# A change to a kernel

A Trainium2 kernel in raw Bass. Each change is traced through the code before it is run; then its result is given, and at the end why.

## The inputs

From the reference program:

~~~python
D_MODEL = 1024
BATCH = 1
SEQ = 512
DEPTH = 2
GRID_W = 64
CTX_LEN = 256
N_MIXERS = 2
GLA_HEADS = 4
GLA_DK = D_MODEL // 2
GLA_DV = D_MODEL
GLA_HEAD_K = GLA_DK // GLA_HEADS
GLA_HEAD_V = GLA_DV // GLA_HEADS
GLA_GATE_RANK = 16
GLA_TAU = 16.0
GLA_CHUNK = 64
LRU_WIDTH = D_MODEL
LRU_BLOCKS = 4
LRU_BLOCK = LRU_WIDTH // LRU_BLOCKS
LRU_C = 8.0
CONV_W = 4
CONV_LEFT = 2
FFN_HIDDEN = -(-8 * D_MODEL // (3 * 256)) * 256
EPS = 1e-6
kernel_name = "hybrid_gla_rglru_prefix_dit"
_drawn_inputs = setup_inputs
def setup_inputs(seed: int = 0) -> dict:
    key = jax.random.key(seed)
    ks = list(jax.random.split(key, 32))
    n_gla = (DEPTH + 1) // 2
    n_lru = DEPTH // 2
    D = D_MODEL
    nrm = lambda k, shape, s: jax.random.normal(k, shape, jnp.float32) * s
    u_a = jax.random.uniform(ks[21], (n_lru, 2, LRU_WIDTH), jnp.float32, 0.9, 0.999)
    s_root = u_a ** (1.0 / LRU_C)
    return {
        'x': nrm(ks[0], (BATCH, SEQ, D), 1.0),
        'c': nrm(ks[1], (BATCH, D), 1.0),
        'ctx': nrm(ks[2], (BATCH, CTX_LEN, D), 1.0),
        'c_ctx': nrm(ks[3], (D,), 1.0),
        'norm_mix_g': 1.0 + nrm(ks[4], (DEPTH, D), 0.1),
        'norm_ffn_g': 1.0 + nrm(ks[5], (DEPTH, D), 0.1),
        'w_mod': nrm(ks[6], (DEPTH, D, 6 * D), D ** -0.5),
        'b_mod': nrm(ks[7], (DEPTH, 6 * D), 0.02),
        'gla_w_in': nrm(ks[8], (n_gla, D, 2 * GLA_DK + 2 * GLA_DV), D ** -0.5),
        'gla_gate_w1': nrm(ks[9], (n_gla, 2, D, GLA_GATE_RANK), D ** -0.5),
        'gla_gate_w2': nrm(ks[10], (n_gla, 2, GLA_GATE_RANK, GLA_DK), GLA_GATE_RANK ** -0.5),
        'gla_gate_b': nrm(ks[11], (n_gla, 2, GLA_DK), 0.5),
        'gla_head_norm_g': 1.0 + nrm(ks[12], (n_gla, GLA_HEAD_V), 0.1),
        'gla_w_out': nrm(ks[13], (n_gla, GLA_DV, D), GLA_DV ** -0.5),
        'lru_w_in': nrm(ks[14], (n_lru, D, 2 * LRU_WIDTH), D ** -0.5),
        'lru_conv_w': nrm(ks[15], (n_lru, CONV_W, LRU_WIDTH), CONV_W ** -0.5),
        'lru_conv_b': nrm(ks[16], (n_lru, LRU_WIDTH), 0.02),
        'lru_gate_a_w': nrm(ks[17], (n_lru, 2, LRU_BLOCKS, LRU_BLOCK, LRU_BLOCK), LRU_BLOCK ** -0.5),
        'lru_gate_a_b': nrm(ks[18], (n_lru, 2, LRU_WIDTH), 0.1),
        'lru_gate_x_w': nrm(ks[19], (n_lru, 2, LRU_BLOCKS, LRU_BLOCK, LRU_BLOCK), LRU_BLOCK ** -0.5),
        'lru_gate_x_b': nrm(ks[20], (n_lru, 2, LRU_WIDTH), 0.1),
        'lru_lambda': jnp.log(s_root) - jnp.log1p(-s_root),
        'lru_w_out': nrm(ks[22], (n_lru, LRU_WIDTH, D), LRU_WIDTH ** -0.5),
        'ffn_w1': nrm(ks[23], (DEPTH, D, FFN_HIDDEN), D ** -0.5),
        'ffn_w3': nrm(ks[24], (DEPTH, D, FFN_HIDDEN), D ** -0.5),
        'ffn_w2': nrm(ks[25], (DEPTH, FFN_HIDDEN, D), FFN_HIDDEN ** -0.5),
        'final_norm_g': 1.0 + nrm(ks[26], (D,), 0.1),
    }
def setup_inputs(seed=0):
    import zlib
    import numpy as np
    out = dict(_drawn_inputs(seed))
    spreads = {}
    factors = {'lru_gate_a_b': 4.921}
    for name, (base, spread) in spreads.items():
        noise = np.random.default_rng([zlib.crc32(name.encode()), seed]).standard_normal(out[name].shape)
        drawn = base * np.exp(spread * noise) if base else spread * noise
        out[name] = __import__('jax').numpy.asarray(drawn.astype(out[name].dtype))
    for name, factor in factors.items():
        out[name] = (out[name] * factor).astype(out[name].dtype)
    return out
~~~

## The kernel

This version passes the check below. Parts that the changes do not touch are left out, as marked.

~~~python
from contextlib import ExitStack, contextmanager
import concourse.bass as bass
from concourse import mybir
P = 128
F32 = mybir.dt.float32
F32R = mybir.dt.float32r
BF16 = mybir.dt.bfloat16
I32 = mybir.dt.int32
ALU = mybir.AluOpType
ACT = mybir.ActivationFunctionType
LAT, CTX = 512, 256
TOK = LAT + CTX
D = 1024
KT = D // P
HEADS = 4
CHUNK = 64
NCH = TOK // CHUNK
TT = TOK // P
TAU = 16.0
RANK = 16
EPS = 1e-6
GRID_W = 64
ROWS = LAT // GRID_W
FFN = 2816
FT = FFN // P
FFN_PARTS = [(0, 8), (8, 8), (16, 6)]
CONV_W = 4
LRU_C = 8.0
DK_SCALE = float(P) ** -0.5
BOTH = [(0, 0, LAT), (1, LAT, CTX)]
ONLY_LAT = [(0, 0, LAT)]
Q_TURN = 0
Q_STAT = [[4, 58], [0, 0]]
Q_T = 5
Q_HEAD = 6
PER_HEAD = 10
Q_NORM = Q_HEAD + HEADS * PER_HEAD
Q_G = Q_NORM + HEADS
# ... lines 39 to 41 left out
FFN_DUOS = sum(n + 4 for _, n in FFN_PARTS)
Q_STAT[1][0] = Q_FFN0 + FFN_DUOS
Q_LRU = Q_STAT[1][0] + 1
PER_BLOCK = 6
# ... lines 46 to 48 left out
Q_FINAL = Q_FFN1 + FFN_DUOS
C_GATE1 = 0
C_HEAD = 1
C_G = C_HEAD + 2 * HEADS
C_OUT0 = C_G + 4
C_FFN0 = C_OUT0 + 4
C_LRU = C_FFN0 + FFN_DUOS
C_OUT1 = C_LRU + 12
C_FFN1 = C_OUT1 + 4
CHUNKS = C_FFN1 + FFN_DUOS
assert (CHUNKS - 1) % 2 == 0
SEC_FIRST = [1, 0]
SEC_HEAD = 2
V_BMOD, V_NMIX, V_NFFN = 0, 96, 112
V_C, V_GB, V_HN, V_CW, V_CB, V_BA, V_BX, V_LAM, V_END = 0, 16, 24, 26, 58, 66, 82, 98, 114
class Steps:
    def __init__(self, eng, sem):
        self.eng, self.sem, self.base, self.k, self.i, self.per = eng, sem, 0, 0, 0, 0
    def mark(self, ins):
        ins.then_inc(self.sem, 1)
        self.k += 1
    def wait(self):
        self.eng.wait_ge(self.sem, self.base + self.i * self.per + self.k)
    def link(self, ins):
        self.mark(ins)
        self.wait()
    @contextmanager
    def loop(self, n, per):
        self.base, self.k, self.per = self.base + self.k, 0, per
        with self.eng.Fori(0, n) as i:
            self.i = i
            yield i
        assert self.k == per, (self.k, per)
        self.base, self.k, self.i, self.per = self.base + n * per, 0, 0, 0
def build(nc, x, c, ctx_in, c_ctx, norm_mix_g, norm_ffn_g, w_mod, b_mod, gla_w_in, gla_gate_w1, gla_gate_w2,
# ... lines 84 to 86 left out
    with es:
        at = [-(-nc.sbuf_base // 64) * 64]
        def region(nbytes):
            start = at[0]
            at[0] += -(-nbytes // 32) * 32
            assert at[0] <= nc.sbuf_usable_end, at[0]
            return start
        def place(name, shape, dt, offset):
            return nc.alloc_sbuf_tensor_at(name, shape, dt, offset=offset)
        KB = 1024
        X_AT, A_AT, H_AT = region(24 * KB), region(48 * KB), region(48 * KB)
        W_AT, M_AT, T_AT = region(48 * KB), region(8 * KB), region(24 * KB)
        def small(name, shape, dt=F32):
            n = 2 if dt == BF16 else 4
            for s in shape[1:]:
                n *= s
            return place(name, shape, dt, region(n))
# ... lines 104 to 119 left out
        o_all = place("o_all", [P, 8, TOK], F32, H_AT)
# ... lines 121 to 133 left out
        silu_g = [place(f"silu_g{b}", [P, 2, TOK], F32, T_AT + 18 * KB - 6 * KB * b) for b in range(2)]
        o_rinv = place("o_rinv", [P, HEADS, TOK], F32, H_AT + 24 * KB)
        gate = place("gate", [P, 2, TOK], F32, T_AT)
        hid = place("hid", [P, 2, TOK], F32, T_AT + 6 * KB)
        GAP = 2
        UW = LAT + GAP + CTX
# ... lines 140 to 142 left out
        U_AT = H_AT + 44 * KB
# ... lines 144 to 146 left out
        u_pad = place("u_pad", [P, 2, UW + 4], F32, T_AT + 12 * KB)
        UP_END = T_AT + 12 * KB + 2 * 4 * (UW + 4)
# ... lines 149 to 158 left out
        vec = small("vec", [P, 2, P])
# ... lines 160 to 168 left out
        duo_psum = [es.enter_context(nc.psum_tensor(f"duo{b}", [P, 3, 512], F32)) for b in range(2)]
        vec_psum = es.enter_context(nc.psum_tensor("vec_psum", [P, 512], F32))
        mod_psum = es.enter_context(nc.psum_tensor("mod_psum", [P, 512], F32))
        def sem(name):
            return es.enter_context(nc.semaphore(name))
# ... lines 174 to 178 left out
        hi_ready, lo_ready = sem("hi_ready"), sem("lo_ready")
# ... lines 180 to 183 left out
        duo_moved = [sem(f"duo_moved{b}") for b in range(2)]
        act_step, dve_step = sem("act_step"), sem("dve_step")
        squared, summed, scaled, hi_split, a_ready = (sem("squared"), sem("summed"), sem("scaled"),
                                                      sem("hi_split"), sem("a_ready"))
        z_logged, cum_ready, exps_ready = sem("z_logged"), sem("cum_ready"), sem("exps_ready")
        o_squared, o_summed, rinv_ready, gated = (sem("o_squared"), sem("o_summed"), sem("rinv_ready"),
                                                  sem("gated"))
        hid_ready = sem("hid_ready")
        conv_done, u_ready, sig_done, tanh_done, a_sq, factor, root, scanned, lruc_ready = (
            sem("conv_done"), sem("u_ready"), sem("sig_done"), sem("tanh_done"), sem("a_sq"), sem("factor"),
            sem("root"), sem("scanned"), sem("lruc_ready"))
        u_rounded = sem("u_rounded")
        y_rooted, final_g_loaded, stored = sem("y_rooted"), sem("final_g_loaded"), sem("stored")
        l_exp, l_w = sem("l_exp"), sem("l_w")
        def duo(q):
            return duo_psum[q % 2]
        def state_psum(q, s):
            if s < 4:
                return duo(par(q))[:, s % 2, (s // 2) * 256:(s // 2) * 256 + 256]
            return duo(par(q))[:, 2, 0:256] if s == 4 else vec_psum[:, 0:256]
        def half(i):
            if isinstance(i, tuple):
                base, per, reg = i
                assert per % 2 == 0
                return base // 2 + (per // 2) * reg
            return i // 2
        def whole(i):
            return i[0] + i[1] * i[2] if isinstance(i, tuple) else i
        def plus(i, k):
            return (i[0] + k, i[1], i[2]) if isinstance(i, tuple) else i + k
        def par(i):
            return (i[0] if isinstance(i, tuple) else i) % 2
        def wait_done(eng, q):
            eng.wait_ge(duo_done, whole(q) + 1)
        def wait_moved(eng, q):
            eng.wait_ge(duo_moved[par(q)], half(q) + 1)
        def moved(ins, q):
            ins.then_inc(duo_moved[par(q)], 1)
        NPREP = {(0, 0): 0, (0, 1): 1, (1, 0): 2, (1, 1): 3}
        A_READY = {}
        order = [("prep", 0, 0), ("out", 0), ("prep", 0, 1), ("prep", 1, 0), ("out", 1), ("prep", 1, 1)]
        for n, key in enumerate(order):
            A_READY[key] = 8 * n
        block = es.enter_context(nc.Block())
        @block.sync
        def _(sp):
            def raw_free(ch):
                n = whole(ch)
                if isinstance(ch, tuple) or ch >= 2:
                    sp.wait_ge(lo_ready, n - 1)
            def load(ch, first, second):
                raw_free(ch)
                for dst, src in (first, second):
                    sp.dma_start(dst, src).then_inc(raw_loaded[par(ch)], 16)
            def columns(ch, w, col, rows=8):
                r = raw[par(ch)]
                v = w.rearrange("(k p) n -> p k n", p=P)
                m = rows // 2
                load(ch, (r[:, 0:m], v[:, 0:m, bass.ds(col, 256)]), (r[:, m:rows], v[:, m:rows, bass.ds(col, 256)]))
            def mod_pieces(u, layer, col):
                v = w_mod[layer].rearrange("(k p) n -> p k n", p=P)
                for p in range(8):
                    sp.wait_ge(mod_used, whole(u) + p + 1)
                    sp.dma_start(mod_ring[p % 2][:], v[:, :, bass.ds(col + p * P, P)]).then_inc(mod_loaded[p % 2], 16)
            def rows(dst, src):
                sp.dma_start(dst, src).then_inc(vec_loaded, 16)
            r0, r1 = vec_rows[:, 0], vec_rows[:, 1]
            rows(r0[V_BMOD:V_BMOD + 96], b_mod.rearrange("l (m p) -> (l m) p", p=P))
# ... lines 252 to 255 left out
            rows(r1[V_GB:V_GB + 8], gla_gate_b.rearrange("j d (m p) -> (j d m) p", p=P))
            rows(r1[V_HN:V_HN + 2], gla_head_norm_g.rearrange("j (m p) -> (j m) p", p=P))
            rows(r1[V_CW:V_CW + 32], lru_conv_w.rearrange("j w (m p) -> (j w m) p", p=P))
            rows(r1[V_CB:V_CB + 8], lru_conv_b.rearrange("j (m p) -> (j m) p", p=P))
            rows(r1[V_BA:V_BA + 16], lru_gate_a_b.rearrange("j d (m p) -> (j d m) p", p=P))
            rows(r1[V_BX:V_BX + 16], lru_gate_x_b.rearrange("j d (m p) -> (j d m) p", p=P))
            rows(r1[V_LAM:V_LAM + 16], lru_lambda.rearrange("j d (m p) -> (j d m) p", p=P))
            sp.dma_start(x_rows[:, 0:4], x[0].rearrange("(t p) n -> p t n", p=P)).then_inc(x_loaded, 16)
            sp.dma_start(x_rows[:, 4:6], ctx_in[0].rearrange("(t p) n -> p t n", p=P)).then_inc(x_loaded, 16)
            for b, sec in enumerate(SEC_FIRST):
                sp.dma_start(mod_first[b][:], w_mod[0].rearrange("(k p) n -> p k n", p=P)[:, :, sec * D:(sec + 1) * D]
                             ).then_inc(first_loaded[b], 16)
            sp.wait_ge(pads_made, 1)
            g1 = gla_gate_w1[0].rearrange("d (k p) r -> d p k r", p=P)
            load(C_GATE1, (raw[0][:, :, 0:RANK], g1[0]), (raw[0][:, :, 32:32 + RANK], g1[1]))
            qk = gla_w_in[0, :, 0:2 * LAT].rearrange("(k p) (s n) -> p k s n", p=P, s=2)
            sp.wait_ge(gate2_zeroed, 1)
            with sp.Fori(0, HEADS) as h:
                ch = (C_HEAD, 2, h)
                r = raw[par(ch)]
                load(ch, (r[:, :, 0:P], qk[:, :, 0, bass.ds(h * P, P)]), (r[:, :, P:2 * P], qk[:, :, 1, bass.ds(h * P, P)]))
                columns(plus(ch, 1), gla_w_in[0], 2 * LAT + 256 * h)
                sp.wait_ge(duo_done, Q_HEAD - 5 + PER_HEAD * h)
                for d in range(2):
                    sp.dma_start(gate2[32 * d:32 * d + RANK, d], gla_gate_w2[0, d, :, bass.ds(h * P, P)]
# ... lines 281 to 285 left out
            def out_loads(c0, w):
                with sp.Fori(0, 2) as i:
                    for b in range(2):
                        columns((c0 + b, 2, i), w, 512 * i + 256 * b)
# ... lines 290 to 322 left out
            ffn_loads(1)
            sp.wait_ge(mod_used, 2 + 8 * 10)
            sp.dma_start(final_g[:], final_norm_g.partition_broadcast(P)).then_inc(final_g_loaded, 16)
            y_dram = out[0].rearrange("(t p) n -> t p n", p=P)
            for t in range(4):
                wait_moved(sp, Q_FINAL + t)
                sp.dma_start(y_dram[t], y_rows[t][:]).then_inc(stored, 16)
            sp.wait_ge(stored, 64)
        @block.gpsimd
        def _(pool):
            pool.memset(raw[0][:, :, 0:P], 0.0).then_inc(pads_made, 1)
            pool.memset(ident[:], 0.0)
            pool.memset(ones[:], 1.0)
            pool.memset(mask[:], 1.0)
            pool.memset(resets[:], 1.0)
            pool.memset(zero[:], 0.0)
            pool.memset(eps[:], EPS).then_inc(pads_made, 1)
            pool.wait_ge(pads_made, 2)
            pool.memset(resets[:, :, 0:1], 0.0)
            pool.affine_select(out=ident[:], in_=ident[:], compare_op=ALU.not_equal, fill=1.0, base=0,
                               pattern=[[-1, P]], channel_multiplier=1)
            pool.affine_select(out=mask[:, 0], in_=mask[:, 0], compare_op=ALU.is_ge, fill=0.0, base=0,
                               pattern=[[1, P]], channel_multiplier=-1)
            pool.affine_select(out=mask[:, 1], in_=mask[:, 1], compare_op=ALU.is_ge, fill=0.0, base=0,
                               pattern=[[-1, P]], channel_multiplier=1).then_inc(pads_made, 1)
            pool.wait_ge(pads_made, 3)
            pool.memset(mask[0:CHUNK, 0, CHUNK:P], 0.0)
            pool.memset(mask[CHUNK:P, 1, 0:CHUNK], 0.0).then_inc(consts_made, 1)
            def low(ch, cols=256):
                b = par(ch)
                pool.wait_ge(hi_ready, whole(ch) + 1)
                pool.tensor_tensor(w_lo[b][:, :, 0:cols], raw[b][:, :, 0:cols],
                                   w_hi[b][:, :, 0:cols].bitcast(F32), ALU.subtract).then_inc(lo_ready, 1)
            low(C_GATE1, P)
            with pool.Fori(0, (CHUNKS - 1) // 2) as i:
                for b in range(2):
                    low((1 + b, 2, i))
        @block.tensor
        def _(pe):
            def duo_wait(q):
                if isinstance(q, tuple) or q >= 2:
                    pe.wait_ge(duo_moved[par(q)], half(q))
            def chunk_wait(ch):
                pe.wait_ge(hi_ready, whole(ch) + 1)
                pe.wait_ge(lo_ready, whole(ch) + 1)
            def tile_out(ps, t, part, n):
                return ps[:, t, 0:n] if part == 0 else ps[:, 2, t * CTX:t * CTX + n]
            def tile_pair(ch, q, parts, act_hi, act_lo, rows=8, ready=None, pieces=None, cols=(0, 1), k0=0):
# ... lines 371 to 390 left out
                return mm
            def a_wait(key):
                return lambda k: pe.wait_ge(a_ready, A_READY[key] + k + 1)
            def mod_piece(u, p):
                if p == 0:
                    pe.wait_ge(mod_ready, whole(section_of(u)))
                pe.wait_ge(mod_loaded[p % 2], 16 * (half(plus(u, p)) + 1))
                for k in range(KT):
                    mm = pe.matmul(mod_psum[:, 2 * p:2 * p + 2], mod_ring[p % 2][:, k], cs[:, k], start=k == 0,
                                   stop=k == KT - 1, skip_group_check=True)
                mm.then_inc(mod_used, 1)
            def section_of(u):
                return (2 + u[0] // 8, 1, u[2])
            def rms_sum(q, parts, src, ready, n):
                pe.wait_ge(ready, n)
                duo_wait(q)
                for part, s, w in parts:
                    mm = pe.matmul(tile_out(duo(q), 0, part, w), ones[:], src[:, s:s + w], start=True, stop=True)
                mm.then_inc(duo_done, 1)
# ... lines 410 to 434 left out
            rms_sum(Q_STAT[0][0], BOTH, sqsum, summed, 8)
            tile_pair(C_GATE1, Q_T, BOTH, a_hi, a_lo, ready=a_wait(("prep", 0, 0)), cols=(0,)).then_inc(duo_done, 1)
            wait_moved(pe, Q_T)
            with pe.Fori(0, HEADS) as h:
# ... lines 439 to 512 left out
            with pe.Fori(0, 2) as i:
                for b in range(2):
                    tile_pair((C_G + b, 2, i), (Q_G + b, 2, i), BOTH, a_hi, a_lo).then_inc(duo_done, 1)
            def project_out(layer, parts):
                c0, q0 = (C_OUT0, Q_OUT0) if layer == 0 else (C_OUT1, Q_OUT1)
                with pe.Fori(0, 2) as i:
                    for b in range(2):
                        tile_pair((c0 + b, 2, i), (q0 + b, 2, i), parts, a_hi, a_lo,
                                  ready=a_wait(("out", layer)) if b == 0 else None).then_inc(duo_done, 1)
            def ffn(layer, parts):
# ... lines 523 to 525 left out
                for part, (first, n) in enumerate(FFN_PARTS):
                    with pe.Fori(0, n // 2) as i:
                        piece = (lambda p: mod_piece((8 * HEADS, 8, i), p)) if layer == 0 and part == 0 else None
                        tile_pair((ch, 2, i), (q, 2, i), parts, a_hi, a_lo, ready=a_wait(("prep", layer, 1)),
                                  pieces=piece).then_inc(duo_done, 1)
                        tile_pair((ch + 1, 2, i), (q + 1, 2, i), parts, a_hi, a_lo).then_inc(duo_done, 1)
                    ch, q, hb = ch + n, q + n, hb + n // 2
                    with pe.Fori(0, 2) as i:
                        for b in range(2):
                            rd = (lambda k: pe.wait_ge(hid_ready, hb - n // 2 + k // 2 + 1) if k % 2 == 0 else None)
                            tile_pair((ch + b, 2, i), (q + b, 2, i), parts, h_hi, h_lo, rows=n,
                                      ready=rd if b == 0 else None).then_inc(duo_done, 1)
# ... lines 538 to 541 left out
            with pe.Fori(0, 2) as i:
                for b in range(2):
                    q0, ch = (Q_LRU + 6 * b, 12, i), (C_LRU + 3 * b, 6, i)
                    tile_pair(ch, q0, BOTH, a_hi, a_lo, ready=a_wait(("prep", 1, 0)) if b == 0 else None,
                              pieces=(lambda p: mod_piece((8 * HEADS + 32, 8, i), p)) if b == 0 else None
                              ).then_inc(duo_done, 1)
# ... lines 548 to 564 left out
        def _(act):
            steps = Steps(act, act_step)
            def high(ch, q_before, cols=256):
                if not isinstance(ch, tuple) and ch >= CHUNKS:
                    return
                b = par(ch)
                act.wait_ge(raw_loaded[b], 32 * (half(ch) + 1))
                if q_before is not None:
                    wait_done(act, q_before)
                act.activation(w_hi[b][:, :, 0:cols], raw[b][:, :, 0:cols], ACT.Copy).then_inc(hi_ready, 1)
            def part_psum(q, part):
                ps = duo(par(q))
                return ps[:, 0:2, :] if part == 0 else ps[:, 2, :].rearrange("p (t n) -> p t n", t=2)
            def tile_psum(q, t, part):
                ps = duo(par(q))
                return ps[:, t, :] if part == 0 else ps[:, 2, t * CTX:(t + 1) * CTX]
            def prep(layer, which, parts, q_resid):
                n = 2 * layer + which
                width = parts[-1][1] + parts[-1][2]
                for m in range(KT):
                    if q_resid is not None:
                        wait_moved(act, q_resid + m // 2)
                    if m >= 2:
                        act.wait_ge(summed, 8 * n + m - 1)
                    act.activation(sq[m % 2][:, 0:width], xres[:, m, 0:width], ACT.Square).then_inc(squared, 1)
                q = Q_STAT[layer][which]
                wait_done(act, q)
                for part, s, w in parts:
                    ins = act.activation(rinv[:, s:s + w], tile_psum(q, 0, part), ACT.Sqrt, bias=eps[:, 0:1],
                                         scale=1.0 / D)
                    if part == parts[-1][0]:
                        moved(ins, q)
                sec = 6 * layer + 3 * which
                if n == 0:
                    act.wait_ge(mod_ready, 2)
                for m in range(KT):
                    act.wait_ge(scaled, 8 * n + m + 1)
                    for part, s, w in parts:
                        dst, src = a_hi[:, m, s:s + w], normed[m % 2][:, s:s + w]
                        if part == 0 and (layer, which) == (1, 0):
                            dst = dst.rearrange("p (c r) -> p r c", r=ROWS)
                            src = src.rearrange("p (r c) -> p r c", r=ROWS)
                        ins = act.activation(dst, src, ACT.Identity, bias=mod[:, sec, m, part:part + 1])
                    ins.then_inc(hi_split, 1)
            act.wait_ge(vec_ready, 1)
            act.activation(cs[:].rearrange("p k v -> p v k"), vec[:, 1, V_C:V_C + 16].rearrange("p (v k) -> p v k", v=2),
                           ACT.Silu).then_inc(cs_ready, 1)
            act.wait_ge(l_w, 1)
            act.activation(lw[:, 0], lw[:, 3], ACT.Exp, scale=-1.0).then_inc(l_exp, 1)
# ... lines 614 to 628 left out
            with steps.loop(HEADS, 10) as h:
# ... lines 630 to 649 left out
                ch = (C_HEAD, 2, h)
                high(plus(ch, 2), plus(q0, 1))
                act.wait_ge(exps_ready, h + 1)
                wait_done(act, plus(q0, 2))
                moved(act.activation(v_tok[:].rearrange("p t n -> p (t n)"),
                                     duo(par(q0))[:].rearrange("p b n -> p (b n)"), ACT.Copy), plus(q0, 2))
                high(plus(ch, 3), plus(q0, 2))
                wait_done(act, plus(q0, 3))
                moved(act.activation(k_tok[:].rearrange("p t n -> p (t n)"),
                                     duo(par(plus(q0, 3)))[:].rearrange("p b n -> p (b n)"), ACT.Copy), plus(q0, 3))
                qo = plus(q0, 9)
                wait_done(act, qo)
                src = duo(par(qo))[:].rearrange("p b (t v n) -> p v (b t) n", t=2, v=2)
                steps.mark(act.activation(o_all[:, bass.ds(2 * h, 1)].rearrange("p o (t n) -> p (o t) n", n=P), src[:, 0],
                                          ACT.Copy))
                moved(act.activation(o_all[:, bass.ds(2 * h + 1, 1)].rearrange("p o (t n) -> p (o t) n", n=P), src[:, 1],
                                     ACT.Copy), qo)
            wait_moved(act, Q_HEAD + HEADS * PER_HEAD - 1)
            for h in range(HEADS):
                if h >= 2:
                    act.wait_ge(o_summed, h - 1)
                act.activation(o_sq[h % 2][:], o_all[:, 2 * h:2 * h + 2], ACT.Square).then_inc(o_squared, 1)
            for h in range(HEADS):
                wait_done(act, Q_NORM + h)
                for part, s, n in BOTH:
                    ins = act.activation(o_rinv[:, h, s:s + n], tile_psum(Q_NORM + h, 0, part), ACT.Sqrt,
                                         bias=eps[:, 0:1], scale=1.0 / 256)
                    if part:
                        moved(ins, Q_NORM + h)
            with steps.loop(2, 2) as i:
                for b in range(2):
                    q = (Q_G + b, 2, i)
                    wait_done(act, q)
                    act.wait_ge(gated, 2 * i + b) if b == 1 else act.wait_ge(gated, 2 * i)
                    steps.mark(act.activation(silu_g[b][:, :, 0:LAT], part_psum(q, 0), ACT.Silu))
                    moved(act.activation(silu_g[b][:, :, LAT:TOK], part_psum(q, 1), ACT.Silu), q)
                    high((C_G + b + 2, 2, i), q)
            def split_out(layer, parts):
                src = o_all if layer == 0 else lru_o
                width = parts[-1][1] + parts[-1][2]
                last = Q_OUT0 - 1 if layer == 0 else Q_OUT1 - 1
                wait_done(act, last)
                if layer == 0:
                    act.wait_ge(gated, 4)
                else:
                    act.wait_ge(scanned, 4)
                n = 8 * (1 if layer == 0 else 4)
                for m in range(KT):
                    act.activation(a_hi[:, m, 0:width], src[:, m, 0:width], ACT.Copy).then_inc(hi_split, 1)
                c0, q0 = (C_OUT0, Q_OUT0) if layer == 0 else (C_OUT1, Q_OUT1)
                with act.Fori(0, 2) as i:
                    for b in range(2):
                        high((c0 + 2 + b, 2, i), (q0 + b, 2, i))
            def ffn(layer, parts):
                ch, q = (C_FFN0, Q_FFN0) if layer == 0 else (C_FFN1, Q_FFN1)
                for part, (first, n) in enumerate(FFN_PARTS):
                    with act.Fori(0, n // 2) as i:
                        wait_done(act, (q, 2, i))
                        if part or layer:
                            act.wait_ge(duo_moved[(q + 1) % 2], half((q + 1, 2, i)))
                        else:
                            act.wait_ge(duo_moved[(q + 1) % 2], half((q + 1, 2, i)))
                        for k, s, w in parts:
                            ins = act.activation(gate[:, :, s:s + w], part_psum(q, k), ACT.Silu)
                            if k == parts[-1][0]:
                                moved(ins, q)
                        high((ch + 2, 2, i), (q, 2, i))
                        high((ch + 3, 2, i), (q + 1, 2, i))
                    ch, q = ch + n, q + n
                    last = layer == 1 and part == len(FFN_PARTS) - 1
                    if last:
                        for b in range(2):
                            high(ch + 2 + b, q + b)
                    else:
                        with act.Fori(0, 2) as i:
                            for b in range(2):
                                high((ch + 2 + b, 2, i), (q + b, 2, i))
                    ch, q = ch + 4, q + 4
            split_out(0, BOTH)
            prep(0, 1, BOTH, Q_OUT0)
            ffn(0, BOTH)
            prep(1, 0, BOTH, Q_FFN0 + FFN_DUOS - 4)
            with steps.loop(2, 44) as i:
                for b in range(2):
                    q0, ch, n = (Q_LRU + 6 * b, 12, i), (C_LRU + 3 * b, 6, i), 2 * i + b
                    wait_done(act, q0)
                    act.wait_ge(conv_done, n)
                    steps.mark(act.activation(u_pad[:, :, 2:2 + LAT], part_psum(q0, 0), ACT.Copy))
                    moved(act.activation(u_pad[:, :, 2 + LAT + GAP:2 + UW], part_psum(q0, 1), ACT.Copy), q0)
                    act.wait_ge(gates_loaded, 32 * n + 32)
                    high(plus(ch, 2), q0)
                    act.wait_ge(conv_done, n + 1)
                    act.wait_ge(scanned, n)
                    steps.mark(act.activation(u_hi[:, :, 0:LAT], u_conv[:, :, 0:LAT], ACT.Copy))
                    act.activation(u_hi[:, :, LAT:TOK], u_conv[:, :, LAT + GAP:UW], ACT.Copy).then_inc(u_rounded, 1)
                    wait_done(act, plus(q0, 1))
                    moved(act.activation(lru_y[:], part_psum(plus(q0, 1), 0), ACT.Gelu_apprx_tanh), plus(q0, 1))
                    high(plus(ch, 3), plus(q0, 1))
                    for gi in range(4):
                        q = plus(q0, 2 + gi)
                        col = (V_BA if gi < 2 else V_BX) + 8 * (gi % 2)
                        wait_done(act, q)
                        for t in range(2):
                            for part, s, w in BOTH:
                                ins = act.activation(gates_r[:, gi, t, s:s + w], tile_psum(q, t, part), ACT.Sigmoid,
                                                     bias=vec[:, 1, bass.ds(col + 2 * n + t, 1)])
                                if t == 1 and part == 1:
                                    moved(ins, q)
                                else:
                                    steps.mark(ins)
                    wait_moved(act, plus(q0, 4))
                    wait_moved(act, plus(q0, 5))
                    act.wait_ge(lruc_ready, 1)
                    for d in range(2):
                        for t in range(2):
                            steps.mark(act.activation(scan_h[d][:, t], gates_r[:, d, t], ACT.Tanh,
                                                      scale=lru_c[:, 0, bass.ds(8 * d + 2 * n + t, 1)]))
                    steps.wait()
                    for d in range(2):
                        for t in range(2):
                            steps.mark(act.activation(gates_r[:, d, t], gates_r[:, d, t], ACT.Exp,
                                                      scale=lru_c[:, 1, bass.ds(8 * d + 2 * n + t, 1)]))
                    steps.wait()
                    for d in range(2):
                        act.wait_ge(factor, 3 * n + 1 + d)
# ... lines 775 to 790 left out
        def _(dve):
            steps = Steps(dve, dve_step)
            def part_psum(q, part):
                ps = duo(par(q))
                return ps[:, 0:2, :] if part == 0 else ps[:, 2, :].rearrange("p (t n) -> p t n", t=2)
            def tile_psum(q, t, part):
                ps = duo(par(q))
                return ps[:, t, :] if part == 0 else ps[:, 2, t * CTX:(t + 1) * CTX]
            def section(s, row):
                dve.wait_ge(mod_used, 8 * whole(s) - 6 if isinstance(s, tuple) else (s + 1 if s < 2 else 8 * s - 6))
                r = whole(row)
                dve.tensor_tensor(mod[:, bass.ds(r, 1)].rearrange("p o m v -> p (o m) v"),
                                  mod_psum[:, 0:16].rearrange("p (m v) -> p m v", v=2),
                                  vec[:, 0, bass.ds(V_BMOD + 8 * r, 8)].unsqueeze(2).broadcast_to([P, 8, 2]),
                                  ALU.add).then_inc(mod_ready, 1)
            def prep(layer, which, parts):
                n = 2 * layer + which
                width = parts[-1][1] + parts[-1][2]
                g = vec[:, 0, (V_NMIX if which == 0 else V_NFFN) + 8 * layer:][:, 0:8]
                sec = 6 * layer + 3 * which
                dve.wait_ge(mod_ready, [1, 6, 10, 12][n])
                steps.link(dve.scalar_tensor_tensor(out=gain[:, n], in0=mod[:, sec + 1], scalar=1.0,
                                                    in1=g.unsqueeze(2).broadcast_to([P, 8, 2]), op0=ALU.add,
                                                    op1=ALU.mult))
                for m in range(KT):
                    dve.wait_ge(squared, 8 * n + m + 1)
                    if m == 0:
                        ins = dve.tensor_copy(sqsum[:, 0:width], sq[0][:, 0:width])
                    else:
                        dve.wait_ge(summed, 8 * n + m)
                        ins = dve.tensor_tensor(sqsum[:, 0:width], sqsum[:, 0:width], sq[m % 2][:, 0:width], ALU.add)
                    ins.then_inc(summed, 1)
                if n == 0:
                    section(1, SEC_FIRST[1])
                wait_moved(dve, Q_STAT[layer][which])
                steps.link(dve.reciprocal(rinv[:, 0:width], rinv[:, 0:width]))
                if n == 0:
                    dve.wait_ge(mod_ready, 2)
                def scale(m):
                    if m >= 2:
                        dve.wait_ge(hi_split, HI_SPLIT[n] + m - 1)
                    for part, s, w in parts:
                        ins = dve.scalar_tensor_tensor(out=normed[m % 2][:, s:s + w], in0=xres[:, m, s:s + w],
                                                       scalar=gain[:, n, m, part:part + 1], in1=rinv[:, s:s + w],
                                                       op0=ALU.mult, op1=ALU.mult)
                    ins.then_inc(scaled, 1)
                scale(0)
                for m in range(KT):
                    if m + 1 < KT:
                        if m >= 1:
                            dve.wait_ge(a_ready, 8 * A_ORDER[("prep", layer, which)] + m)
                        scale(m + 1)
                    dve.wait_ge(hi_split, HI_SPLIT[n] + m + 1)
                    for part, s, w in parts:
                        dst, hi, src = a_lo[:, m, s:s + w], a_hi[:, m, s:s + w], normed[m % 2][:, s:s + w]
                        if part == 0 and (layer, which) == (1, 0):
                            dst = dst.rearrange("p (c r) -> p r c", r=ROWS)
                            hi = hi.rearrange("p (c r) -> p r c", r=ROWS)
                            src = src.rearrange("p (r c) -> p r c", r=ROWS)
                        ins = dve.scalar_tensor_tensor(out=dst, in0=src, scalar=mod[:, sec, m, part:part + 1],
                                                       in1=hi.bitcast(F32), op0=ALU.add, op1=ALU.subtract)
                    ins.then_inc(a_ready, 1)
            dve.wait_ge(vec_turned, 1)
            steps.mark(dve.tensor_copy(vec[:, 0], vec_psum[:, 0:P]))
            dve.tensor_copy(vec[:, 1, 0:V_END], vec_psum[:, P:P + V_END]).then_inc(vec_ready, 1)
            dve.wait_ge(vec_ready, 1)
            steps.wait()
            lam = vec[:, 1, V_LAM:V_LAM + 16]
            steps.link(dve.tensor_scalar(lw[:, 1], lam, -1.0, 0.0, ALU.mult, ALU.max))
# ... lines 860 to 888 left out
            with steps.loop(HEADS, 30) as h:
# ... lines 890 to 922 left out
                for d in range(2):
# ... lines 924 to 926 left out
                    if d == 0:
                        steps.mark(ins)
                moved(ins, qa)
                for g, (d, chunks) in enumerate(STATE_GROUPS):
                    qu = plus(q0, 5 + g)
                    wait_done(dve, qu)
                    for s, n in enumerate(chunks):
                        u = state_psum(qu, s)
                        new = STATE_AFTER[d][n]
                        if STATE_BEFORE[d][n] is None:
                            ins = dve.tensor_copy(states[:, new], u)
                        else:
                            ins = dve.scalar_tensor_tensor(out=states[:, new], in0=states[:, STATE_BEFORE[d][n]],
                                                           scalar=decay[:, d, n:n + 1], in1=u, op0=ALU.mult,
                                                           op1=ALU.add)
                        if s == len(chunks) - 1:
                            moved(ins, qu)
                            wait_moved(dve, qu)
                        else:
                            steps.link(ins)
            for h in range(HEADS):
                dve.wait_ge(o_squared, h + 1)
                dve.tensor_tensor(o_sum[h % 2][:], o_sq[h % 2][:, 0], o_sq[h % 2][:, 1], ALU.add).then_inc(o_summed, 1)
                if h >= 1:
                    wait_moved(dve, Q_NORM + h - 1)
                    dve.reciprocal(o_rinv[:, h - 1], o_rinv[:, h - 1]).then_inc(rinv_ready, 1)
            wait_moved(dve, Q_NORM + HEADS - 1)
            dve.reciprocal(o_rinv[:, HEADS - 1], o_rinv[:, HEADS - 1]).then_inc(rinv_ready, 1)
            dve.wait_ge(rinv_ready, HEADS)
            with steps.loop(2, 4) as i:
                for b in range(2):
                    for t in range(2):
                        o = o_all[:, bass.ds(4 * i + 2 * b + t, 1)].rearrange("p o n -> p (o n)")
                        steps.mark(dve.scalar_tensor_tensor(out=o, in0=o, scalar=vec[:, 1, V_HN + t:V_HN + t + 1],
                                                            in1=o_rinv[:, bass.ds(2 * i + b, 1)].rearrange("p o n -> p (o n)"),
                                                            op0=ALU.mult, op1=ALU.mult))
                    steps.wait()
                    wait_moved(dve, (Q_G + b, 2, i))
                    o = o_all[:, bass.ds(4 * i + 2 * b, 2)]
                    dve.tensor_tensor(o, o, silu_g[b][:], ALU.mult).then_inc(gated, 1)
            def project_out(layer, parts):
                src = o_all if layer == 0 else lru_o
                width = parts[-1][1] + parts[-1][2]
                n = 8 if layer == 0 else 32
                for m in range(KT):
                    dve.wait_ge(hi_split, n + m + 1)
                    dve.tensor_tensor(a_lo[:, m, 0:width], src[:, m, 0:width], a_hi[:, m, 0:width].bitcast(F32),
                                      ALU.subtract).then_inc(a_ready, 1)
                q0 = Q_OUT0 if layer == 0 else Q_OUT1
                residual_loop(q0, layer, 2, parts, permuted=layer == 1)
            def residual_loop(q0, layer, place_, parts, permuted=False):
                with steps.loop(2, 2 * (2 * len(parts) - 1)) as i:
                    for b in range(2):
                        q, tile = (q0 + b, 2, i), 4 * i + 2 * b
                        wait_done(dve, q)
                        for t in range(2):
                            for part, s, w in parts:
                                xt = xres[:, bass.ds(tile + t, 1), s:s + w].rearrange("p o n -> p (o n)")
                                src = tile_psum(q, t, part)
                                if permuted:
                                    xt = xt.rearrange("p (r c) -> p r c", r=ROWS)
                                    src = src.rearrange("p (c r) -> p r c", r=ROWS)
                                g = mod[:, 6 * layer + place_, bass.ds(tile + t, 1), part:part + 1]
                                ins = dve.scalar_tensor_tensor(out=xt, in0=src, scalar=g.rearrange("p o n -> p (o n)"),
                                                               in1=xt, op0=ALU.mult, op1=ALU.add)
                                if t == 1 and part == parts[-1][0]:
                                    moved(ins, q)
                                else:
                                    steps.mark(ins)
                        wait_moved(dve, q)
            def ffn(layer, parts):
                q = Q_FFN0 if layer == 0 else Q_FFN1
                width = parts[-1][1] + parts[-1][2]
                for part, (first, n) in enumerate(FFN_PARTS):
                    with steps.loop(n // 2, 2 if len(parts) == 2 else 1) as i:
                        wait_moved(dve, (q, 2, i))
                        wait_done(dve, (q + 1, 2, i))
                        dve.wait_ge(hid_ready, HID[layer][part] + i)
                        for k, s, w in parts:
                            ins = dve.tensor_tensor(hid[:, :, s:s + w], part_psum(q + 1, k), gate[:, :, s:s + w], ALU.mult)
                            if k == parts[-1][0]:
                                moved(ins, q + 1)
                            else:
                                steps.mark(ins)
                        wait_moved(dve, (q + 1, 2, i))
                        hh = h_hi[:, bass.ds(2 * i, 2), 0:width]
                        steps.link(dve.tensor_copy(hh, hid[:, :, 0:width]))
                        dve.tensor_tensor(h_lo[:, bass.ds(2 * i, 2), 0:width], hid[:, :, 0:width], hh.bitcast(F32),
                                          ALU.subtract).then_inc(hid_ready, 1)
                        if layer == 0 and part == 0:
                            section((SEC_HEAD + HEADS, 1, i), (6, 1, i))
                    q += n
                    residual_loop(q, layer, 5, parts)
                    q += 4
            project_out(0, BOTH)
            prep(0, 1, BOTH)
            ffn(0, BOTH)
            prep(1, 0, BOTH)
            dve.wait_ge(a_ready, 8 * (A_ORDER[("prep", 1, 0)] + 1))
            for lo_, hi_ in ((0, 2), (2 + LAT, 2 + LAT + GAP), (2 + UW, UW + 4)):
                steps.mark(dve.memset(u_pad[:, :, lo_:hi_], 0.0))
            steps.wait()
            with steps.loop(2, 44) as i:
                for b in range(2):
                    q0, n = (Q_LRU + 6 * b, 12, i), 2 * i + b
                    wait_moved(dve, q0)
                    for j in range(CONV_W):
                        for t in range(2):
                            col = vec[:, 1, bass.ds(V_CW + 8 * j + 2 * n + t, 1)]
                            if j == 0:
                                ins = dve.tensor_scalar(u_conv[:, t], u_pad[:, t, 0:UW], col,
                                                        vec[:, 1, bass.ds(V_CB + 2 * n + t, 1)], ALU.mult, ALU.add)
                            else:
                                ins = dve.scalar_tensor_tensor(out=u_conv[:, t], in0=u_pad[:, t, j:j + UW], scalar=col,
                                                               in1=u_conv[:, t], op0=ALU.mult, op1=ALU.add)
                            if j == CONV_W - 1 and t == 1:
                                ins.then_inc(conv_done, 1)
                            else:
                                steps.mark(ins)
                        if j < CONV_W - 1:
                            steps.wait()
                    dve.wait_ge(u_rounded, n + 1)
                    steps.mark(dve.tensor_tensor(u_lo[:, :, 0:LAT], u_conv[:, :, 0:LAT], u_hi[:, :, 0:LAT].bitcast(F32),
# ... lines 1050 to 1065 left out
                    for d in range(2):
# ... lines 1067 to 1070 left out
                        for t in range(2):
                            a_, b_, o_ = gates_r[:, d, t], gates_r[:, 2 + d, t], scan_h[d][:, t]
                            cx = [v[:, LAT:TOK][:, order_] for v in (o_, a_, b_)]
                            steps.mark(dve.tensor_tensor_scan(*cx, 0.0, ALU.mult, ALU.add))
                        steps.wait()
                        for t in range(2):
                            a_, b_, o_ = gates_r[:, d, t], gates_r[:, 2 + d, t], scan_h[d][:, t]
                            lt = [v[:, 0:LAT][:, order_] for v in (o_, a_, b_)]
                            last = o_[:, LAT:LAT + 1] if d else o_[:, TOK - 1:TOK]
                            steps.mark(dve.tensor_tensor_scan(*lt, last, ALU.mult, ALU.add))
                        steps.wait()
                    steps.link(dve.tensor_tensor(scan_h[0][:, :, 0:LAT], scan_h[0][:, :, 0:LAT], scan_h[1][:, :, 0:LAT],
                                                 ALU.add))
                    wait_moved(dve, plus(q0, 1))
                    dve.tensor_tensor(lru_o[:, bass.ds(2 * n, 2)], scan_h[0][:, :, 0:LAT], lru_y[:], ALU.mult
                                      ).then_inc(scanned, 1)
                    if b == 0:
                        section((SEC_HEAD + HEADS + 4, 1, i), (10, 1, i))
# ... lines 1089 to 1099 left out
SCAN = [[8, 9, 10, 11, 0, 1, 2, 3, 4, 5, 6, 7], [11, 10, 9, 8, 7, 6, 5, 4, 3, 2, 1, 0]]
STATE_BASE = [11, 0]
STATE_AFTER = [{n: STATE_BASE[d] + s for s, n in enumerate(SCAN[d][:11])} for d in range(2)]
STATE_BEFORE = [{n: (STATE_BASE[d] + s - 1 if s else None) for s, n in enumerate(SCAN[d])} for d in range(2)]
STATE_GROUPS = [(1, SCAN[1][0:6]), (1, SCAN[1][6:11]), (0, SCAN[0][0:6]), (0, SCAN[0][6:11])]
HID = [[0, 4, 8], [11, 15, 19]]
HI_SPLIT = [0, 16, 24, 40]
A_ORDER = {("prep", 0, 0): 0, ("out", 0): 1, ("prep", 0, 1): 2, ("prep", 1, 0): 3, ("out", 1): 4, ("prep", 1, 1): 5}
_INS = ["x", "c", "ctx", "c_ctx", "norm_mix_g", "norm_ffn_g", "w_mod", "b_mod", "gla_w_in", "gla_gate_w1",
# ... lines 1109 to 1111 left out
def kernel(**inputs):
# ... lines 1113 to 1118 left out
    for name in _INS:
        a = _np.ascontiguousarray(inputs[name])
        arrays[f"in_{name}_dram"] = a
        args.append(nc.dram_tensor(f"in_{name}_dram", a.shape, _mybir.dt.from_np(a.dtype), kind="ExternalInput").ap())
    args.append(nc.dram_tensor("out_dram", (1, LAT, D), _mybir.dt.float32, kind="ExternalOutput").ap())
# ... lines 1124 to 1127 left out
~~~

## The check

Each version is built for the chip and then run in the instruction-level simulator with its race detector on. The run must end, and the outputs must be finite and agree with the reference within bounds. A version can fail by a data race, a semaphore race, a deadlock, NaN or inf, wrong values, a read of memory that it has not written, or a refusal by the build. The simulator fills memory that was never written with NaN and refuses most reads of bytes that still belong to an earlier tile. The race detector takes semaphore waits and drains, with what follows from them, as order. Queue order serves between TensorE's matmuls and transposes, except in the row-tile case below; on another engine it does not order a compute instruction's write after an earlier compute instruction's read, whatever the distance. It also counts as data races, when nothing orders them, two engines on one PSUM bank and 32-partition quadrant, reads included; two matmuls from different row tiles of one tiling mode into one bank and quadrant; and two Pool instructions in which different Q7 cores both read or both write the same 16 partitions, the cores being counted from each operand's start partition. A wait on an engine's compute instruction covers its earlier compute instructions. Most reads of SBUF or PSUM bytes last written under another tensor's name are refused, padding included.

## Change 1, to the kernel above

~~~diff
--- before.py
+++ after.py
@@ -219,18 +219,14 @@
             eng.wait_ge(duo_moved[par(q)], half(q) + 1)
         def moved(ins, q):
             ins.then_inc(duo_moved[par(q)], 1)
-        NPREP = {(0, 0): 0, (0, 1): 1, (1, 0): 2, (1, 1): 3}
-        A_READY = {}
-        order = [("prep", 0, 0), ("out", 0), ("prep", 0, 1), ("prep", 1, 0), ("out", 1), ("prep", 1, 1)]
-        for n, key in enumerate(order):
-            A_READY[key] = 8 * n
+        A_READY = {key: KT * n for key, n in A_ORDER.items()}
         block = es.enter_context(nc.Block())
         @block.sync
         def _(sp):
             def raw_free(ch):
                 n = whole(ch)
                 if isinstance(ch, tuple) or ch >= 2:
-                    sp.wait_ge(lo_ready, n - 1)
+                    sp.wait_ge(lo_ready, n if isinstance(ch, tuple) and ch[0] == 1 else n - 1)
             def load(ch, first, second):
                 raw_free(ch)
                 for dst, src in (first, second):
@@ -676,14 +672,14 @@
                                          bias=eps[:, 0:1], scale=1.0 / 256)
                     if part:
                         moved(ins, Q_NORM + h)
-            with steps.loop(2, 2) as i:
-                for b in range(2):
-                    q = (Q_G + b, 2, i)
-                    wait_done(act, q)
-                    act.wait_ge(gated, 2 * i + b) if b == 1 else act.wait_ge(gated, 2 * i)
-                    steps.mark(act.activation(silu_g[b][:, :, 0:LAT], part_psum(q, 0), ACT.Silu))
-                    moved(act.activation(silu_g[b][:, :, LAT:TOK], part_psum(q, 1), ACT.Silu), q)
-                    high((C_G + b + 2, 2, i), q)
+            for h in range(HEADS):
+                q = Q_G + h
+                wait_done(act, q)
+                if h >= 2:
+                    act.wait_ge(gated, h - 1)
+                act.activation(silu_g[h % 2][:, :, 0:LAT], part_psum(q, 0), ACT.Silu)
+                moved(act.activation(silu_g[h % 2][:, :, LAT:TOK], part_psum(q, 1), ACT.Silu), q)
+                high(C_G + h + 2, q)
             def split_out(layer, parts):
                 src = o_all if layer == 0 else lru_o
                 width = parts[-1][1] + parts[-1][2]
@@ -692,8 +688,7 @@
                 if layer == 0:
                     act.wait_ge(gated, 4)
                 else:
-                    act.wait_ge(scanned, 4)
-                n = 8 * (1 if layer == 0 else 4)
+                    act.wait_ge(scanned, 5)
                 for m in range(KT):
                     act.activation(a_hi[:, m, 0:width], src[:, m, 0:width], ACT.Copy).then_inc(hi_split, 1)
                 c0, q0 = (C_OUT0, Q_OUT0) if layer == 0 else (C_OUT1, Q_OUT1)
@@ -705,10 +700,7 @@
                 for part, (first, n) in enumerate(FFN_PARTS):
                     with act.Fori(0, n // 2) as i:
                         wait_done(act, (q, 2, i))
-                        if part or layer:
-                            act.wait_ge(duo_moved[(q + 1) % 2], half((q + 1, 2, i)))
-                        else:
-                            act.wait_ge(duo_moved[(q + 1) % 2], half((q + 1, 2, i)))
+                        act.wait_ge(duo_moved[(q + 1) % 2], half((q + 1, 2, i)))
                         for k, s, w in parts:
                             ins = act.activation(gate[:, :, s:s + w], part_psum(q, k), ACT.Silu)
                             if k == parts[-1][0]:
@@ -733,13 +725,12 @@
                 for b in range(2):
                     q0, ch, n = (Q_LRU + 6 * b, 12, i), (C_LRU + 3 * b, 6, i), 2 * i + b
                     wait_done(act, q0)
-                    act.wait_ge(conv_done, n)
                     steps.mark(act.activation(u_pad[:, :, 2:2 + LAT], part_psum(q0, 0), ACT.Copy))
                     moved(act.activation(u_pad[:, :, 2 + LAT + GAP:2 + UW], part_psum(q0, 1), ACT.Copy), q0)
                     act.wait_ge(gates_loaded, 32 * n + 32)
                     high(plus(ch, 2), q0)
                     act.wait_ge(conv_done, n + 1)
-                    act.wait_ge(scanned, n)
+                    act.wait_ge(scanned, n + 1)
                     steps.mark(act.activation(u_hi[:, :, 0:LAT], u_conv[:, :, 0:LAT], ACT.Copy))
                     act.activation(u_hi[:, :, LAT:TOK], u_conv[:, :, LAT + GAP:UW], ACT.Copy).then_inc(u_rounded, 1)
                     wait_done(act, plus(q0, 1))
@@ -953,17 +944,15 @@
             wait_moved(dve, Q_NORM + HEADS - 1)
             dve.reciprocal(o_rinv[:, HEADS - 1], o_rinv[:, HEADS - 1]).then_inc(rinv_ready, 1)
             dve.wait_ge(rinv_ready, HEADS)
-            with steps.loop(2, 4) as i:
-                for b in range(2):
-                    for t in range(2):
-                        o = o_all[:, bass.ds(4 * i + 2 * b + t, 1)].rearrange("p o n -> p (o n)")
-                        steps.mark(dve.scalar_tensor_tensor(out=o, in0=o, scalar=vec[:, 1, V_HN + t:V_HN + t + 1],
-                                                            in1=o_rinv[:, bass.ds(2 * i + b, 1)].rearrange("p o n -> p (o n)"),
-                                                            op0=ALU.mult, op1=ALU.mult))
-                    steps.wait()
-                    wait_moved(dve, (Q_G + b, 2, i))
-                    o = o_all[:, bass.ds(4 * i + 2 * b, 2)]
-                    dve.tensor_tensor(o, o, silu_g[b][:], ALU.mult).then_inc(gated, 1)
+            for h in range(HEADS):
+                for t in range(2):
+                    o = o_all[:, 2 * h + t]
+                    steps.mark(dve.scalar_tensor_tensor(out=o, in0=o, scalar=vec[:, 1, V_HN + t:V_HN + t + 1],
+                                                        in1=o_rinv[:, h], op0=ALU.mult, op1=ALU.mult))
+                steps.wait()
+                wait_moved(dve, Q_G + h)
+                o = o_all[:, 2 * h:2 * h + 2]
+                dve.tensor_tensor(o, o, silu_g[h % 2][:], ALU.mult).then_inc(gated, 1)
             def project_out(layer, parts):
                 src = o_all if layer == 0 else lru_o
                 width = parts[-1][1] + parts[-1][2]
@@ -1001,7 +990,6 @@
                     with steps.loop(n // 2, 2 if len(parts) == 2 else 1) as i:
                         wait_moved(dve, (q, 2, i))
                         wait_done(dve, (q + 1, 2, i))
-                        dve.wait_ge(hid_ready, HID[layer][part] + i)
                         for k, s, w in parts:
                             ins = dve.tensor_tensor(hid[:, :, s:s + w], part_psum(q + 1, k), gate[:, :, s:s + w], ALU.mult)
                             if k == parts[-1][0]:
@@ -1013,6 +1001,7 @@
                         steps.link(dve.tensor_copy(hh, hid[:, :, 0:width]))
                         dve.tensor_tensor(h_lo[:, bass.ds(2 * i, 2), 0:width], hid[:, :, 0:width], hh.bitcast(F32),
                                           ALU.subtract).then_inc(hid_ready, 1)
+                        dve.wait_ge(hid_ready, HID[layer][part] + i + 1)
                         if layer == 0 and part == 0:
                             section((SEC_HEAD + HEADS, 1, i), (6, 1, i))
                     q += n
@@ -1024,8 +1013,9 @@
             prep(1, 0, BOTH)
             dve.wait_ge(a_ready, 8 * (A_ORDER[("prep", 1, 0)] + 1))
             for lo_, hi_ in ((0, 2), (2 + LAT, 2 + LAT + GAP), (2 + UW, UW + 4)):
-                steps.mark(dve.memset(u_pad[:, :, lo_:hi_], 0.0))
-            steps.wait()
+                ins = dve.memset(u_pad[:, :, lo_:hi_], 0.0)
+            ins.then_inc(scanned, 1)
+            dve.wait_ge(scanned, 1)
             with steps.loop(2, 44) as i:
                 for b in range(2):
                     q0, n = (Q_LRU + 6 * b, 12, i), 2 * i + b
~~~

### Trace

1. The diff, in order.
   - `A_READY` comes from `A_ORDER`; `NPREP` goes.
   - `raw_free` waits `lo_ready >= n` for tuples of base 1.
   - Act's G loop is unrolled, with other `gated` waits, no `steps.mark`, and integer `q` and chunks (`silu_g`, `duo`, `w_hi`).
   - `split_out` waits `scanned` 5, and unused `n` goes.
   - Two equal ffn branches merge.
   - Act's LRU loop drops `conv_done, n` and waits `scanned, n + 1`.
   - DVE's G loop is unrolled.
   - DVE's `hid_ready` wait moves from the top of the ffn iteration to after the increment.
   - The `u_pad` memsets leave `dve_step`, and the last one increments `scanned`.

2. `A_READY`. `A_ORDER` gives 0..5 in the same key order as the removed list, so `KT * n` is 0, 8, 16, 24, 32, 40, as before. `A_ORDER` is a module name that the DVE code already reads inside `build`. `NPREP` has no reader in the printed lines; `prep` computes its own `n`. Values are identical.

3. `raw_free`. Can the stricter wait lock up? Only `(C_HEAD, 2, h)` has base 1, since `C_HEAD = 1`; `plus(ch, 1)` has base 2.
   - h=0: chunk 1 waits `lo_ready >= 1`, the low half of chunk 0. Chunk 0's load was issued before, and `low(C_GATE1, P)` is Pool's first; it needs only `hi_ready >= 1`. Act's line for it is left out, but chunk 0 must come before chunk 1 because `hi_ready` counts in order.
   - h=1: chunk 3 waits 3, the low half of chunk 2. Chunk 2 was loaded in trip 0. It has to be split before head 0's V product, which does not use chunk 3.
   - h=2: chunk 5 waits 5, the low half of chunk 4. Act splits it in iteration 0 by `high(plus(ch, 3), plus(q0, 2))`, after tile 8.
   - h=3: chunk 7 waits 7, chunk 6, split in iteration 1 after that head's third tile.
   
   None of these splits needs the load that waits on it: from h=1 on, raw 2h was issued one trip earlier, and for h=2 and h=3 the PE tile is of an earlier head, whose gate2 loads precede it on sp. The reader of the buffer being overwritten, chunk n-2, has incremented `lo_ready` to n-1 < n. The wait is stronger and acyclic.

4. Act's G loop: the release of `silu_g`. `Q_G = 6 + 40 + 4 = 50`, so `par(q) = h % 2`.
   - h=0: no wait; the old one was `gated >= 0`.
   - h=1: no wait; the old one was `gated >= 1`.
   - h=2: `gated >= 1`, so head 0's `dve.tensor_tensor(o, o, silu_g[h % 2][:], ALU.mult)` has read buffer 0.
   - h=3: `gated >= 2`, head 1, buffer 1.
   
   Reuse is closed at the exact counts.

5. Did the old wait at h=1 also guard whatever lay at `T_AT + 12 KB`..18 KB, where `silu_g[1]` sits? The placements of `o_sq` and `o_sum` are left out, so assume overlap. `wait_done(act, Q_G + 1)` needs `duo_done` 52, which follows PE's `Q_NORM` matmuls. Those read `o_sum` after DVE's `o_summed` increments, and these follow the DVE reads of `o_sq`. What DVE may still be running is the reciprocals and multiplies on `o_rinv` (H_AT + 24 KB) and `o_all` (H_AT), neither in T, and head 0's product, which also reads `silu_g[0]` at `T_AT + 18 KB`, outside the bytes of `silu_g[1]`. The head loop's DVE work precedes `o_summed` too. The removed wait guarded nothing further.

6. The rest of act's G loop. `moved` sits on the second activation, and a wait on it covers the first, so the missing mark exposes no PSUM or `silu_g` byte. `high(C_G + h + 2, q)` names chunks 11, 12, 13, 14, as the tuples did; for 11, `half` is 5 and the wait is `raw_loaded[1] >= 192`, the same. Chunk 11 overwrites `w_hi[1]`, last used by chunk 9 at tile 50, which is the tile waited for; PE also waited for Pool's low half of 9. `Steps` carries `base + k`, so four fewer act marks shift later targets together.

7. DVE's G loop. `o_all[:, 2 * h + t]` and `o_rinv[:, h]` are both [P, 768], and `vec[..., V_HN + t]` is a [P,1] scalar. The marks outside a loop raise `k` by 2 per head, 8 in all; `steps.wait()` waits `base + k`, with `i = per = 0`. The in-place product follows that wait and `wait_moved(dve, Q_G + h)`. For h=3, tiles 6 and 7 are written and `gated` reaches 4, which `split_out(0)` awaits. The following `steps.loop` takes up `base + k`. Legal and ordered.

8. `hid_ready`. The concern is that `hid`, read by the `h_lo` subtraction, is overwritten next trip. The counts:
   - layer 0 part 0: i=0 increments to 1 and waits 0+0+1; i=3 waits 4.
   - part 1 begins with 4 already awaited and waits 5..8.
   - part 2 waits 9..11.
   - layer 1 begins after 11; its last trip waits 19+2+1=22, the total.
   
   Each wait is met by the increment just before it, so nothing hangs, and each overwrite of `hid` in the next trip is preceded by it. Step marks stay at 2 (or 1) per trip. The merged branches in act's ffn had the same text.

9. `conv_done, n` removed. Act rewrites `u_pad` at block n while conv n-1 may read it? In block n-1 act executed `act.wait_ge(conv_done, n + 1)` with its own n, which is exactly `conv_done >= n` here. At n=0 the removed wait was for zero. Redundant wait.

10. `scanned`. The last memset makes it 1. Blocks 0..3 make it 2..5. Act's wait at block 0 is for 1, met by the memset; at block 3 it is for 4, meaning block 2 is scanned; `split_out(1)` waits 5, all four. All increments are DVE's and ordered by its own chain. The first two memsets carry no increment, but `dve.wait_ge(scanned, 1)` covers them before the conv reads the pads. Act's data columns 2..513 and 516..771 miss the memset columns 0..1, 514..515 and 772..775. Any `scanned` wait in a left-out line cannot be checked; the printed ones are all rebased.

11. Weighing. No printed line leaves a race, a lock or a changed value. The riskiest new access is act's write of `silu_g[1]` at h=1 without a `gated` wait; `wait_done(act, q)`, behind PE's `Q_NORM` products, closes it. What is left is a hidden use of `NPREP` or `scanned`. The version is expected to pass.

Verdict before the run: it passes the check (chance of passing: 92 in 100).

### Result

The version passed the check.

## Why change 1 passed

A near version failed with a data race:

~~~text
RaceCondition: Single-core race (core 0)
READ(u_pad_100) without proper synchronization with prior op WRITE(u_pad_100) which is DVE instruction #452, but this READ is only synchronized with DVE instructions through #451.
Prior Instruction I-7569 : DVE Memset wait:S[a_ready]>=32 out=[dt.float32@u_pad_100_set:[[1548, 128], [774, 2], [1, 2]]] mode=Const constant=0 
[cut]
~~~

From that version to this one:

~~~diff
--- before.py
+++ after.py
@@ -227,5 +227,5 @@
                 n = whole(ch)
                 if isinstance(ch, tuple) or ch >= 2:
-                    sp.wait_ge(lo_ready, n if ch[0] == 1 else n - 1)
+                    sp.wait_ge(lo_ready, n if isinstance(ch, tuple) and ch[0] == 1 else n - 1)
             def load(ch, first, second):
                 raw_free(ch)
@@ -1016,4 +1016,5 @@
                 ins = dve.memset(u_pad[:, :, lo_:hi_], 0.0)
             ins.then_inc(scanned, 1)
+            dve.wait_ge(scanned, 1)
             with steps.loop(2, 44) as i:
                 for b in range(2):
~~~

The place most easily broken is the padding of `u_pad`. Three DVE memsets write columns 0..1, 514..515 and 772..773, and DVE's first convolution step, `dve.tensor_scalar(u_conv[:, t], u_pad[:, t, 0:UW], ...)`, reads some of them. The old kernel marked each memset on `dve_step` and closed with `steps.wait()`. The change puts one increment on the last memset, `ins.then_inc(scanned, 1)`, and then `dve.wait_ge(scanned, 1)`. By the check's stated rule a wait on an engine's compute instruction covers its earlier compute instructions, so the two unmarked memsets are ordered too.

The near version lacks that wait. Act's `act.wait_ge(scanned, n + 1)` comes only after the convolution, and `wait_moved(dve, q0)` orders act's writes, not DVE's memsets. Its message names a memset, DVE #452, carrying `S[a_ready]>=32`, hence likely the first one, and a READ synchronised only through #451; the reader is unnamed, likely the `j == 0` `tensor_scalar`.

The Trainium skill's Vector engine page says a same-engine read after write is not made safe by the DRAIN and wants a semaphore; whether these bytes would be stale on the chip was not run.

The shifted counts also fit: memset 1, blocks 2 to 5, and `split_out` waits 5.

The trace in hindsight. The forecast was right. Step 10 decided it: it quotes `dve.wait_ge(scanned, 1)` and says it covers the first two memsets before the convolution reads the pads. One number there is false: "772..775". With `UW = 770` the last memset spans `2 + UW` to `UW + 4`, columns 772..773 of a 774-column row; the disjointness from act's columns still holds. Step 3 leaned on left-out act lines for splitting chunks 0 and 2, step 5 on unseen placements of `o_sq` and `o_sum`, and step 10 noted unseen `scanned` waits. The pass settles these for the simulator. Step 11 ranks the `silu_g[1]` write as riskiest, while the near version's run shows the pad wait was a real point of failure.

To carry over. When a change moves the completion signal of several same-engine writes onto the last one's semaphore, check that a wait or an explicit drain, or what follows from them, orders the reading engine after those writes before its first read; another engine's wait placed later does not order it.
